# A change to a kernel

A Trainium2 kernel in raw Bass. Each change is traced through the code before it is run; then its result is given, and at the end why.

## The inputs

From the reference program:

~~~python
D_MODEL = 1024
BATCH = 1
SEQ = 256
DEPTH = 2
HEAD_DIM = 64
NSA_HEADS = 4
DIFF_HEADS = 4
FOX_HEADS = 8
NSA_WIDTH = NSA_HEADS * HEAD_DIM
DIFF_WIDTH = DIFF_HEADS * HEAD_DIM
FOX_WIDTH = FOX_HEADS * HEAD_DIM
MIX_WIDTH = NSA_WIDTH + DIFF_WIDTH + FOX_WIDTH
NSA_KV_HEADS = 1
NSA_GROUP = NSA_HEADS // NSA_KV_HEADS
NSA_BRANCHES = 3
CMP_BLOCK = 32
CMP_STRIDE = 16
CMP_HIDDEN = 256
SLC_BLOCK = 64
SLC_TOPK = 16
WINDOW = 512
DIFF_QK_DIM = HEAD_DIM // 2
DIFF_V_DIM = HEAD_DIM
D_FF = 2752
PLE_DIM = 256
ROPE_THETA = 10000.0
QUERY_BLOCK = 128
SLC_QUERY_BLOCK = 32
LN_EPS = 1e-5
NEG_BIG = -1e30
DEEPNORM_ALPHA = (2.0 * DEPTH) ** 0.25
DEEPNORM_BETA = (8.0 * DEPTH) ** -0.25
IN_SPLITS = (
    NSA_WIDTH,
    6 * NSA_KV_HEADS * HEAD_DIM,
    NSA_BRANCHES * NSA_HEADS,
    2 * DIFF_HEADS * DIFF_QK_DIM,
    2 * DIFF_HEADS * DIFF_QK_DIM,
    DIFF_HEADS * DIFF_V_DIM,
    FOX_WIDTH, FOX_WIDTH, FOX_WIDTH,
    FOX_HEADS,
)
IN_COLS = sum(IN_SPLITS)
N_MOD = 9
def setup_inputs(seed=0):
    out = dict(first_inputs(seed))
    for name, value in second_inputs(seed + 1).items():
        if name != "x":
            out[name + "_2"] = value
    return out
def setup_inputs(seed=0):
    import zlib
    import numpy as np
    out = dict(_drawn_inputs(seed))
    spreads = {}
    factors = {'fox_b_f': 51.448,
     'nsa_pos_k': 200.0,
     'nsa_pos_v': 200.0,
     'nsa_phi_k1': 28.798,
     'nsa_phi_k2': 28.361,
     'diff_lambda': 5.678,
     'diff_subln_g': 176.418,
     'ple_b_gate': 22.853,
     'conv_pw1_b_2': 8.0,
     'conv_dw_b_2': 6.09,
     'conv_ln_g_2': 3.005,
     'conv_ln_b_2': 8.0,
     'conv_pw2_b_2': 5.129,
     'attn_sink_2': 8.0,
     'nsa_phi_v1': 3.256,
     'nsa_phi_v2': 2.95}
    for name, (base, spread) in spreads.items():
        noise = np.random.default_rng([zlib.crc32(name.encode()), seed]).standard_normal(out[name].shape)
        drawn = base * np.exp(spread * noise) if base else spread * noise
        out[name] = __import__('jax').numpy.asarray(drawn.astype(out[name].dtype))
    for name, factor in factors.items():
        out[name] = (out[name] * factor).astype(out[name].dtype)
    return out
~~~

## The kernel

This version passes the check below. Parts that the changes do not touch are left out, as marked.

~~~python
import math
from contextlib import ExitStack
import numpy as np
import concourse.bass as bass
from concourse import mybir
P = 128
D = 1024
KT = D // P
S = 256
ST = S // P
DEPTH = 2
FF = 2816
FT = FF // P
Q = 512
RING = 11
STEPS = 11
LOOPS = FT // STEPS
AHEAD = 8
GROUPS = 18
NEG = -1e30
ALPHA = (2.0 * DEPTH) ** 0.25
CMP_BLOCK, CMP_STRIDE = 32, 16
NC = (S - CMP_BLOCK) // CMP_STRIDE + 1
HID = 256
# ... lines 25 to 30 stand in the diff
F32 = mybir.dt.float32
F32R = mybir.dt.float32r
ALU = mybir.AluOpType
ACT = mybir.ActivationFunctionType
AX = mybir.AxisListType
(T_CMP, T_KSLC, T_KWIN, T_FORGET, T_NQ, T_DQ, T_DK, T_FQ, T_FK) = (0, 1, 2, 3, 4, 6, 8, 10, 14)
PROJ_SCALE = [1.0, 1.0, 64 ** -0.5, 32 ** -0.5, 1.0, 64 ** -0.5, 64 ** -0.5, 1.0, 1.0]
V_SLC, V_WIN, V_DIFF, V_FOX, V_ALL = 0, 64, 128, 384, 896
def columns():
    widths = [("ident", P), ("swap64", P), ("swap32", P), ("swapax", P), ("mean", P), ("row_sel", 2), ("low", P), ("high", P),
              ("nsa_cos", S), ("nsa_sin", S), ("diff_cos", S), ("diff_sin", S), ("ax_cos", S), ("ax_sin", S),
              ("cmp_add", ST * NC), ("cmp_mul", ST * NC), ("kc_cos", NC), ("kc_sin", NC),
# ... lines 43 to 53 left out
def lay_constants(inp):
    place, width = columns()
    c = np.zeros((P, width), np.float32)
    def put(name, a, rows=slice(0, P)):
        s, w = place[name]
        c[rows, s:s + w] = a
# ... lines 60 to 86 left out
    seen = (ends[None, None, :] <= np.arange(S).reshape(ST, P).T[:, :, None])
# ... lines 88 to 117 left out
def stream():
    def ffn(key):
        for t in range(FT):
            if t % STEPS == 0:
                yield ("up", key, t, 8, False)
            elif t % STEPS > 1:
# ... lines 124 to 128 left out
    fills = [("ada", l, g, 8, True) for l in range(DEPTH) for g in range(GROUPS)][::-1]
    for l in range(DEPTH):
        yield from ffn(("ffn1", l))
        yield fills.pop()
# ... lines 133 to 140 left out
        yield fills.pop()
        yield from (("rows", ("w_out", l), t, 2, False) for t in range(KT - 2))
        yield ("rows", ("w_out", l), KT - 2, 4, False)
        yield fills.pop()
        yield from ffn(("ffn2", l))
        yield fills.pop()
# ... lines 147 to 150 left out
        if l == DEPTH - 1:
            yield fills.pop()
    for l in range(DEPTH):
        yield fills.pop()
        yield from ffn(("ffn1_2", l))
        yield fills.pop()
        if l == 0:
            for t in range(KT):
                for a in range(2):
                    yield ("up_half", ("conv", 0), (t, a), 2, False)
                    yield fills.pop()
            yield fills.pop()
            yield fills.pop()
            yield ("tile", ("pw2", 0), 0, 4, False)
            yield from (("tile", ("pw2", 0), t, 2, False) for t in range(2, KT))
            yield fills.pop()
        else:
# ... lines 168 to 170 left out
            for _ in range(LATE_FILLS):
                yield fills.pop()
            yield fills.pop()
            yield from tiles(("wo", 0), KT)
        yield from ffn(("ffn2_2", l))
    assert not fills
def raw_quarters():
    return [raw for _, _, _, n, raw in stream() for _ in range(n)]
def lay_weights(inp):
# ... lines 180 to 226 left out
    items = list(stream())
# ... lines 228 to 235 left out
    for kind, key, t, n, _ in items:
# ... lines 237 to 239 left out
        elif kind == "up_half":
# ... lines 241 to 243 left out
        elif kind in ("down", "rows"):
            w = once(kind, key, lambda: by_k(down(key) if kind == "down" else matrix(key)))
            parts = [w[:, i, a * Q:a * Q + Q] for a in range(2) for i in range(t, t + n // 2)]
        elif kind == "tile":
            w = once("tile", key, lambda: by_k(matrix(key)))
            parts = [w[:, 4 * a:4 * a + 4, i * P:i * P + P].reshape(P, -1) for a in range(2) for i in range(t, t + n // 2)]
        elif kind == "values":
            parts = [once("values", key, lambda: by_k(matrix(key)))[:, :, 2 * t * P:2 * t * P + 2 * P].reshape(P, -1)]
        elif kind == "ada":
            parts = [once("ada", key, lambda: by_k(inp["ada_w_2"][key]))[:, :, t * Q:t * Q + Q].reshape(P, -1)]
        elif kind == "phi":
            parts = [np.concatenate([inp[m][key].reshape(CMP_BLOCK, 64, HID).transpose(1, 0, 2)
                                     for m in ("nsa_phi_k1", "nsa_phi_v1")], axis=0).reshape(P, -1)[:, t * n * Q:(t + 1) * n * Q]]
        elif kind == "phi2":
            k2, v2 = by_k(inp["nsa_phi_k2"][key]), by_k(inp["nsa_phi_v2"][key])
            parts = [np.concatenate([k2, k2], axis=2).reshape(P, -1), np.zeros((P, Q - 2 * P), np.float32), v2.reshape(P, -1)]
        elif kind == "ple_p":
# ... lines 261 to 280 left out
    def __call__(self, sem, n=1):
# ... lines 282 to 285 left out
def build(nc, weights, consts, norms, x_in, tokens_in, ctx_in, out, n_quarters):
# ... lines 287 to 289 left out
    with ExitStack() as stack:
        def sb(name, shape, dt=F32):
            return stack.enter_context(nc.sbuf_tensor(name, shape, dt))
        def sem(name):
            return stack.enter_context(nc.semaphore(name))
        ps = stack.enter_context(nc.psum_tensor("ps", [P, 8, 512], F32))
# ... lines 296 to 309 left out
        mods = sb("mods", [P, NMOD, KT, 2])
# ... lines 311 to 358 left out
        square = hidden
# ... lines 360 to 367 left out
        def c(name, rows=slice(0, P)):
            s, w = place[name]
            return cst[rows, s:s + w]
# ... lines 371 to 384 left out
        normed_by_act = sem("normed_by_act")
        normed_by_dve = sem("normed_by_dve")
        x_turned = sem("x_turned")
        quarter_done = sem("quarter_done")
        high_ready = sem("high_ready")
        low_ready = sem("low_ready")
        silu_ready = sem("silu_ready")
        hidden_ready = sem("hidden_ready")
        h_high = sem("h_high")
        h_low = sem("h_low")
        z_ready = sem("z_ready")
        stat_ready = sem("stat_ready")
# ... lines 397 to 402 stand in the diff
        scaled_ready = sem("scaled_ready")
        norm_ready = sem("norm_ready")
        shifted = sem("shifted")
        in_ready = sem("in_ready")
        sig_ready = sem("sig_ready")
        res_ready = sem("res_ready")
        dve_step = sem("dve_step")
        act_step = sem("act_step")
        stored = sem("stored")
        result_ready = sem("result_ready")
        proj_ready = sem("proj_ready")
# ... lines 414 to 467 left out
        rows_turned = sem("rows_turned")
        cols_taken = sem("cols_taken")
# ... lines 470 to 499 left out
        def fills_before(l, n):
            return GROUPS * l + 6 * n + (4 if (n, l) != (2, 1) else 6)
        def has_fill(n, l):
            return (n, l) != (2, 1)
# ... lines 504 to 522 left out
        def pieces(T):
            return [(k, h, cols) for k in range(KT) for h, cols in enumerate(halves(T))]
# ... lines 525 to 560 left out
        def _(sp):
            def load(n, source):
                sp.dma_start(raw[:, n, :], source).then_inc(landed[n], 16)
            def slot_free(q, lap=None):
                before = q - RING
                if RAW[before]:
                    sp.wait_ge(quarter_done, before + 1 + RING)
                else:
                    n = sum(not a for a in RAW[:before + 1])
# ... lines 570 to 591 left out
        class PE:
            def __init__(self, pe):
# ... lines 594 to 596 left out
                self.fills = 0
                self.turns = 0
# ... lines 599 to 619 left out
            def quarter(self, lap=None):
                q, lo = self.q, self.split + 1
                assert not RAW[q]
# ... lines 623 to 626 left out
            def raw_quarter(self):
                q = self.q
                assert RAW[q]
# ... lines 630 to 634 left out
            def group(self, outs, T, lap=None, coming=None, halves=(0, 1)):
                for a in halves:
                    quarters = []
                    for i in range(4):
                        k = 4 * a + i
                        for n, (o, first) in enumerate(outs):
# ... lines 641 to 655 left out
            def ffn(self, T, rms=False):
# ... lines 657 to 687 left out
                        self.done(m)
                for _ in range(2):
                    pe.wait_ge(h_low, self.seen(h_low))
                for a in range(2):
                    two = [self.quarter(), self.quarter()]
                    for i in range(4):
                        d = 4 * a + i
                        for n, (h, lo) in enumerate(two):
                            w = (h[:, i * P:i * P + P], lo[:, i * P:i * P + P])
                            hs = split_at(FT - 2 + n, T)
                            m = self.mm3(y_tile(T, d), w, hs, False, n == 1, skip_group_check=True)
                            if i == 3:
# ... lines 700 to 706 stand in the diff
                    h, lo = lhs(f)
                    return self.mm3(ps[:, 4 + 2 * t + a, :], (h[:, rows], lo[:, rows]), w, first, last, skip_group_check=True)
                for f in range(n - 2):
                    ready(f)
                    for a in range(2):
                        w = self.quarter()
                        for t in range(ST):
                            m = product(t, a, f, w, f == 0, False)
                        self.done(m)
                ready(n - 2)
                ready(n - 1)
                w = [[self.quarter() for _ in range(2)] for _ in range(2)]
# ... lines 719 to 731 left out
            def power(self, T, bank, k):
                n = T // 4
                for j in range(4):
                    m = self.mm(ps[32 * j:32 * j + 32, bank, 0:n], c("mean")[:, 0:32], square[:, k, j * n:j * n + n], k == 0, k == KT - 1,
                                skip_group_check=True)
                if k == KT - 1:
                    m.then_inc(stat_ready, 1)
            def power_of(self, T, k):
                self.pe.wait_ge(sq_ready, self.seen(sq_ready))
                self.power(T, 0, k)
            def spread(self, T, bank):
                n = T // 4
                self.pe.wait_ge(recip_ready, self.seen(recip_ready))
                for part in range(2):
                    for half in range(2):
                        rows = slice(32 * (2 * half + part), 32 * (2 * half + part) + 32)
                        self.mm(ps[:, bank + half, part * n:part * n + n], c("mean", rows), std[rows, 0:n], True, True).then_inc(rstd_ready, 1)
# ... lines 749 to 757 stand in the diff
                if self.turns:
                    self.pe.wait_ge(cols_taken, self.turns)
                self.turns += 1
                self.pe.wait_ge(rows_taken, self.turns)
                for i in range(4):
                    m = self.mm(ps[:, bank, 2 * i:2 * i + 2], row_buf[:, i * P:i * P + P], c("row_sel"), True, True)
                m.then_inc(rows_turned, 1)
# ... lines 765 to 778 stand in the diff
                    self.mm(ps[:, bank, :], r(ident_r[:]), r(low_r[:].unsqueeze(1).broadcast_to([P, 4, P])), True, True, skip_group_check=True)
            def fills_out(self):
                if self.fills:
                    self.pe.wait_ge(rows_taken, self.fills)
                if self.turns:
                    self.pe.wait_ge(cols_taken, self.turns)
            def post_norm(self, scale, eps, g, b):
                pe, seen = self.pe, self.seen
                def turn(t, k):
                    at = k % 2 * S + t * P
                    return nc.tensor.transpose(ps[:, 4 + k // 2, at:at + P], tokens_block(t, k), c("ident"))
                self.fill(2, 3)
                pe.wait_ge(z_ready, seen(z_ready, 4))
                pe.wait_ge(normed_by_act, seen(normed_by_act))
                for k in range(KT):
                    turn(0, k)
                pe.wait_ge(normed_by_dve, seen(normed_by_dve))
                for k in range(KT):
                    if k == 4:
                        pe.wait_ge(normed_by_act, seen(normed_by_act))
                    m = turn(1, k)
                    if k % 2 == 1:
# ... lines 801 to 818 stand in the diff
                self.group([(ps[:, d, 0:S], True) for d in range(4)], S, coming=coming)
                w = [self.raw_quarter() for _ in range(4)]
                p = self.raw_quarter()
                for k in range(2):
                    for a in range(2):
                        for i in range(4):
                            d = 4 * a + i
                            m = self.mm(y_tile(S, d), w[2 * k + a][:, i * P:i * P + P], p[:, k * S:k * S + S], k == 0 and d % 2 == 0, k == 1,
                                        skip_group_check=True)
                        m.then_inc(quarter_done, 2 if k and a else 1)
                for d in range(4, KT):
                    self.pe.wait_ge(sig_ready, self.seen.now(sig_ready) + d - 3)
# ... lines 831 to 835 left out
            def mixer(self, l):
# ... lines 837 to 945 left out
                def scores(first):
# ... lines 947 to 953 left out
                    for m in range(2):
                        for n, (a, b) in enumerate(((high_at, high_at), (low_at, high_at), (high_at, low_at))):
                            for j in pair:
                                qt, kt, p0, wd, _, _ = JOBS[j][1][m]
                                rows = slice(p0, p0 + wd)
                                self.mm(ps[:, score_bank(j), m * S:m * S + kw], r(a(qt)[rows, 0, own]), r(b(kt)[rows, 0, 0:kw]),
                                        m == 0 and n == 0, False, skip_group_check=True)
                    for j in pair:
                        for m in range(2):
                            p0, wd, _, fh = JOBS[j][1][m][2:]
                            rows = slice(p0, p0 + wd)
                            if fh is not None:
                                self.mm(ps[:, score_bank(j), m * S:m * S + kw], r(pick_r[rows, fh:fh + 1].broadcast_to([64, P])), r(forget_r[rows, 0:kw]),
# ... lines 967 to 971 left out
                def blocks(j):
                    t, maps, _, _ = JOBS[j]
                    return [(m, kb, m * S + kb * P, v) for m, (_, _, _, _, v, _) in enumerate(maps) for kb in range(t + 1)]
                self.jobs(len(JOBS), 2, scores, blocks, lambda j, kb, v: val[:, kb, v:v + 64], lambda j: JOBS[j][0] + 1)
                pe.wait_ge(out_taken, seen.now(out_taken))
                self.stream(10)
# ... lines 978 to 981 left out
            def values(self, o, rows):
                for a in range(4):
                    h, lo = self.quarter()
                    for t in rows:
                        for i in range(2):
                            k = 2 * a + i
                            at = 256 * (t - rows[0])
# ... lines 989 to 991 left out
            def jobs(self, n, maps, scores, blocks, v_of, kbs):
                pe, seen = self.pe, self.seen
                e0, p0, o0 = seen.now(exp_done), seen.now(probs_t_ready), seen.now(out_taken)
                for j in range(n + 3):
# ... lines 996 to 999 left out
                    if 2 <= j <= n + 1:
# ... lines 1001 to 1004 left out
                        for i, (m, kb, at, v) in enumerate(blocks(a)):
                            o = nc.tensor.transpose(ps[:, 3 + a % 2, i * P:i * P + P], probs[:, a % 3, at:at + P], c("ident"))
                        o.then_inc(turned, 1)
                    if j >= 3:
# ... lines 1009 to 1012 left out
                        for i, (m, kb, at, v) in enumerate(blocks(a)):
                            o = self.mm(ps[:, 5 + a % 2, m * P:m * P + P], probs_t[:, a % 2, i * P:i * P + P],
                                        v_of(a, kb, v).unsqueeze(1).broadcast_to([P, 2, 64]), kb == 0, kb == kbs(a) - 1)
                        o.then_inc(out_ready, 1)
                seen(exp_done, maps * n), seen(probs_t_ready, n), seen(out_taken, n)
            def turn_heads(self):
                pe, seen = self.pe, self.seen
                pe.wait_ge(heads_whole, seen(heads_whole))
                for t in range(ST):
                    for b in range(2):
                        for i in range(4):
                            o = nc.tensor.transpose(ps[:, 2 * t + b, i * P:i * P + P], heads[:, t, (4 * b + i) * P:(4 * b + i) * P + P], c("ident"))
                        o.then_inc(heads_turned, 1)
                pe.wait_ge(in_ready, seen(in_ready, 4))
# ... lines 1027 to 1033 stand in the diff
                pe, seen = self.pe, self.seen
                coming = self.coming_input(512)
                for n in range(KT):
                    if n >= 2:
                        pe.wait_ge(conv_taken, seen.now(conv_taken) + n - 1)
                    for a in range(2):
                        self.group([(ps[:, 2 * (n % 2) + g, :], True) for g in range(2)], 512, coming=coming if n == 0 else None, halves=(a,))
                        self.fill(6, 7)
                seen(conv_taken, KT)
                self.fill(6, 7)
                self.fill(6, 7)
                for k in range(KT):
                    self.stat(512, 0, z_ready, conv_out, k)
                self.stream(12, 2)
                for k in range(KT):
                    if k % 2 == 0:
                        pe.wait_ge(sq_ready, seen(sq_ready))
                    self.power(512, 1, k)
                self.stream(6, 2)
                self.spread(512, 4)
                self.stream(14, 2)
                coming = self.coming_input(S)
                self.fills_out()
# ... lines 1057 to 1063 stand in the diff
                seen(in_ready, 2 * KT)
                self.group([(ps[:, 0, 0:S], True), (ps[:, 0, S:512], False)], S, coming=[i0 + 2 * k + 1 for k in range(KT)])
                pe.wait_ge(in_ready, seen.now(in_ready))
                for n in range(2, 10):
                    o = ps[:, n // 2, n % 2 * S:n % 2 * S + S] if n < 8 else ps[:, 4 + n % 2, :]
                    self.tile(o, S if n < 8 else 512)
                self.fills_out()
                for a in range(4):
                    h, lo = self.quarter()
                    for t in range(4):
                        for i in range(2):
                            k = 2 * a + i
# ... lines 1076 to 1089 left out
                def scores(first):
                    pair = (first, first + 1)
                    for n, (a, b) in enumerate(((zh, zh), (zl, zh), (zh, zl))):
                        for j in pair:
                            t, p, g, i = JOBS2[j]
                            rows = slice(64 * i, 64 * i + 64)
                            at = S * (4 * p + g) + t * P
                            self.mm(ps[:, score_bank(j), :], r(flat(a)[rows, at:at + P]), r(flat(b)[rows, 2048 + 512 * p:2048 + 512 * p + 512]),
                                    n == 0, False, skip_group_check=True)
                    for j in pair:
                        t = JOBS2[j][0]
                        self.mm(ps[:, score_bank(j), P:2 * P] if t == 0 else ps[:, score_bank(j), 0:P], r(ident_r[:]), r((low_r if t == 0 else high_r)[:]),
                                False, True, skip_group_check=True).then_inc(score_ready, 1)
                def v_of(j, kb, v):
                    t, p, g, i = JOBS2[j]
                    return v_at[:, kb, 64 * (2 * p + i):64 * (2 * p + i) + 64]
                self.jobs(len(JOBS2), 1, scores, lambda j: [(0, kb, kb * P, None) for kb in range(4)], v_of, lambda j: 4)
                self.fill(7, 4)
                self.turn_heads()
# ... lines 1109 to 1116 stand in the diff
            stages(PE(pe))
        class Act:
            def __init__(self, act):
                self.act, self.seen = act, Seen()
                self.by_tile = False
                self.q = 0
                self.s = 0
                self.n = 0
                self.fills = 0
                self.taken = 0
            def f(self, out, in_, func, **kw):
                return nc.scalar.activation(out, in_, func, **kw)
# ... lines 1129 to 1141 left out
            def ahead(self, n=0):
                while self.s < self.q + n + AHEAD:
                    self.high()
# ... lines 1145 to 1168 left out
            def ffn(self, T, rms=False):
# ... lines 1170 to 1172 left out
                self.take_rows()
# ... lines 1174 to 1195 left out
            def take_rows(self):
                if self.taken == self.fills:
                    return
                self.act.wait_ge(quarter_done, self.rows_at + RING)
                if self.taken:
                    self.act.wait_ge(rows_turned, self.taken)
                self.taken += 1
                self.f(row_buf[:], ps[:, self.rows_bank, :], ACT.Copy).then_inc(rows_taken, 1)
            def fill(self, rows=4, cols=6):
                self.take_rows()
                self.q += KT
                self.rows_at, self.rows_bank = self.q, rows
                self.fills += 1
            def root_first(self):
                self.f(spare[:], c("eps")[:, 0:1], ACT.Sqrt)
            def roots_of(self, T, bank):
                self.f(std[:, 0:T // 4], ps[:, bank, 0:T // 4], ACT.Sqrt, bias=c("eps")[:, 4:5], scale=1.0 / D).then_inc(std_ready, 1)
            def scaled(self, T, func, bias, splits):
# ... lines 1214 to 1219 stand in the diff
            def post_norm(self, scale, eps, g, b):
                act, seen = self.act, self.seen
                self.root_first()
                self.fill(2, 3)
                for t in range(ST):
                    act.wait_ge(moments_ready, seen(moments_ready))
                    self.f(root[:, t:t + 1], mean_var[:, t, 1:2], ACT.Sqrt, bias=c("eps")[:, eps:eps + 1]).then_inc(std_ready, 1)
                    act.wait_ge(unit_ready, seen(unit_ready))
                    own = tokens(t) if t == 0 else tokens(t, 2, 2)
                    self.f(own, own, ACT.Identity, bias=unit[:, t, 1:2], scale=unit[:, t, 0:1]).then_inc(normed_by_act, 1)
                for k in range(KT):
                    act.wait_ge(shifted, seen(shifted))
                    self.f(r(zh[:, k, 0:S]), x[:, k, 0:S], ACT.Copy).then_inc(norm_ready, 1)
                    if k < 2:
                        self.ahead(2 * k - 6)
                    if k == 2:
                        self.take_rows()
                    if k in (3, 5, 7):
                        self.ahead(k // 2 - 4)
                seen(in_ready, KT)
            def pre_norm(self, T, n, l):
                act, seen = self.act, self.seen
# ... lines 1242 to 1247 stand in the diff
                    if (n, l) != (0, 0) or k % 2 == 0:
                        act.wait_ge(res_ready, seen(res_ready, T // S if (n, l) != (0, 0) else 1))
                    self.f(square[:, k, 0:T], x[:, k, 0:T], ACT.Square).then_inc(sq_ready, 1)
                if self.by_tile:
                    self.q += 2 * KT
                    self.by_tile = False
                if has_fill(n, l):
                    self.fill(6, 7)
                elif self.taken < fills_before(l, n):
                    self.take_rows()
                self.ahead(-7 if T == 512 else -5)
# ... lines 1259 to 1269 stand in the diff
                self.take_rows()
                for d in range(KT):
                    if d < 4:
                        self.act.wait_ge(quarter_done, self.q + 5 + d + RING)
                        if d == 3:
                            self.q += 13
                            self.ahead(2)
                    else:
                        self.used(2)
                    self.f(square[:, d, 0:S], ps[:, d % 4, d // 4 * S:d // 4 * S + S], ACT.Sigmoid,
                           bias=c(f"ple_b{l}")[:, d:d + 1]).then_inc(sig_ready, 1)
                if l == DEPTH - 1:
                    self.fill()
            def mixer(self, l):
                act, seen = self.act, self.seen
                self.ahead(4)
                self.take_rows()
# ... lines 1287 to 1354 left out
                self.take_rows()
# ... lines 1356 to 1392 left out
            def conv(self):
# ... lines 1394 to 1407 left out
                for n in range(1, KT):
                    act.wait_ge(conv_taken, seen.now(conv_taken) + n + 1)
                    for t in range(SIDES[n]):
# ... lines 1411 to 1415 left out
                        if n == KT - 1:
                            if t in (2, 7):
                                self.fill(6, 7)
                            if t == 11:
                                self.take_rows()
# ... lines 1421 to 1426 left out
                        if t == 5:
                            self.take_rows()
# ... lines 1429 to 1438 left out
                for k in range(0, KT, 2):
                    act.wait_ge(dev_ready, seen(dev_ready))
                    self.f(square[:, k:k + 2, :], conv_out[:, k:k + 2, :], ACT.Square).then_inc(sq_ready, 1)
# ... lines 1442 to 1450 left out
            def attention(self):
# ... lines 1452 to 1472 left out
                self.take_rows()
# ... lines 1474 to 1481 left out
                self.take_rows()
                self.turn_heads()
                self.by_tile = True
            def finish(self):
                act, seen = self.act, self.seen
                self.root_first()
                for k in range(KT):
                    act.wait_ge(res_ready, seen(res_ready))
                    self.f(square[:, k, 0:S], x[:, k, 0:S], ACT.Square).then_inc(sq_ready, 1)
# ... lines 1491 to 1495 left out
        class Dve:
            def __init__(self, dve):
# ... lines 1498 to 1503 left out
                self.fills = 0
                self.taken = 0
# ... lines 1506 to 1526 left out
            def ahead(self, n=0):
                while self.s < self.q + n + AHEAD:
                    self.low()
# ... lines 1530 to 1577 left out
            def y_wait(self, T, d):
                if self.by_tile and self.paired and d < 2:
                    self.used(1 if d else 3)
                elif self.by_tile:
                    self.used(2 if T == 512 else 4)
                elif d % 4 == 3:
# ... lines 1584 to 1586 left out
            def take_cols(self, bank):
                if self.taken == self.fills:
                    return
                g = self.taken % GROUPS
                self.taken += 1
                self.dve.wait_ge(rows_turned, self.taken)
                nc.vector.tensor_copy(mods_raw[:].rearrange("p a k c -> p (a k c)")[:, 8 * g:8 * g + 8], ps[:, bank, 0:8]).then_inc(cols_taken, 1)
                if g % 2 == 1:
                    self.dve.wait_ge(cols_taken, self.taken)
                    self.modulation((self.taken - 1) // GROUPS, g // 2)
            def fill(self, rows=4, cols=6):
                self.take_cols(cols)
                self.q += KT
                self.fills += 1
            def filled(self):
                self.q += KT
                self.fills += 1
            def modulation(self, l, at):
                b = c(f"ada_b{l}")[:, at * KT:at * KT + KT].unsqueeze(2).broadcast_to([P, KT, 2])
                i = self.tt(mods[:, at], mods_raw[:, at], b, ALU.add)
                if at % 3 == 1:
                    self.link(i)
                    gn = c(f"norm_g{l}")[:, at // 3 * KT:at // 3 * KT + KT].unsqueeze(2).broadcast_to([P, KT, 2])
                    i = self.stt(mod_a[:, at // 3], mods[:, at], 1.0, gn, ALU.add, ALU.mult)
                elif at in (2, 8):
                    self.link(i)
                    i = self.ts(mods[:, at], mods[:, at], 0.5, None, ALU.mult)
                i.then_inc(mods_ready, 1)
            def tokens_wait(self):
                if self.norms == 0:
                    self.dve.wait_ge(tokens_landed, 16)
                elif self.norms % 3 == 0:
# ... lines 1619 to 1621 left out
            def post_norm(self, scale, eps, g, b):
                v, seen = self.dve, self.seen
                end = self.q + RING
                pending = self.taken < self.fills
# ... lines 1626 to 1628 left out
                def moments_of(t, a):
# ... lines 1630 to 1635 left out
                    self.stt(z, z, scale, y, ALU.mult, ALU.add).then_inc(z_ready, 1)
# ... lines 1637 to 1653 left out
                for m in range(KT + 1):
                    if m < KT:
                        if m % 2 == 0:
                            v.wait_ge(x_turned, seen(x_turned))
                        self.ts(x[:, m, 0:S], turned_x(m), g[:, m:m + 1], b[:, m:m + 1], ALU.mult, ALU.add).then_inc(shifted, 1)
                    if m >= 1:
# ... lines 1660 to 1665 left out
                        if k == 2 and pending:
                            self.take_cols(3)
                        if k in (3, 5, 7):
                            self.ahead(k // 2 - 4)
                self.ahead()
            def recip_of(self, T):
                self.dve.wait_ge(std_ready, self.seen(std_ready))
                nc.vector.reciprocal(std[:, 0:T // 4], std[:, 0:T // 4]).then_inc(recip_ready, 1)
            def pre_norm(self, T, n, l):
                v, seen = self.dve, self.seen
                if (n, l) == (0, 0):
                    v.wait_ge(ctx_landed, 16)
# ... lines 1678 to 1688 stand in the diff
                rstd = ps[:, 4:6, 0:T // 2]
                items = pieces(T)
                per = T // S
                for m in range(len(items) + 1):
                    if m < len(items):
                        k, h, cols = items[m]
                        if T == 512:
                            self.stt(wide[:, k, cols], x[:, k, cols], mod_a[:, n, k, h:h + 1], rstd[:, h], ALU.mult, ALU.mult).then_inc(scaled_ready, 1)
                        else:
                            self.stt(in_halves(wide[:, k, cols]), in_halves(x[:, k, cols]), mod_a[:, n, k, h:h + 1], rstd, ALU.mult, ALU.mult).then_inc(scaled_ready, 1)
                    if m >= 1:
                        k, h, cols = items[m - 1]
# ... lines 1701 to 1707 stand in the diff
                    self.take_cols(7)
                self.ahead()
            def ple(self, l):
                v, seen = self.dve, self.seen
                self.ahead()
                projected = self.q + 13 + RING
                for n in range(4):
                    self.ahead(4)
                    self.q += 9 if n == 1 else 4
                    v.wait_ge(sig_ready, seen(sig_ready, 2))
                    if n == 0:
                        v.wait_ge(quarter_done, projected)
                    self.link(self.tt(square[:, 2 * n:2 * n + 2, 0:S], square[:, 2 * n:2 * n + 2, 0:S], y_bank(n), ALU.mult))
                    self.tt(x[:, 2 * n:2 * n + 2, 0:S], x[:, 2 * n:2 * n + 2, 0:S], square[:, 2 * n:2 * n + 2, 0:S], ALU.add).then_inc(res_ready, 1)
# ... lines 1722 to 1724 left out
            def rotate(self, x2, bank, name):
# ... lines 1726 to 1731 left out
                self.tt(x2, x2, t, ALU.add).then_inc(rope_ready, 1)
                v.wait_ge(rope_ready, seen(rope_ready))
            def mixer(self, l):
# ... lines 1735 to 1739 left out
                nc.vector.tensor_reduce(lam_s[:, 0:2], lam_t[:].rearrange("p (a b) -> p a b", a=2), AX.X, ALU.add).then_inc(lam_in, 1)
# ... lines 1741 to 1755 left out
                for half in range(2):
                    rows = slice(64 * half, 64 * half + 64)
                    a = raw[rows, :]
                    window = bass.AP(a.tensor, a.offset, [list(a.ap[0]), [1, CMP_BLOCK], [CMP_STRIDE, NC]])
                    pos = c(f"pos{l}", rows).unsqueeze(2).broadcast_to([64, CMP_BLOCK, NC])
                    self.tt(block_kv[rows, :, NC * half:NC * half + NC], window, pos, ALU.add).then_inc(blocks_ready, 1)
                self.used(4)
                v.wait_ge(proj_ready, pr0 + 2)
                self.link(self.ts(fl[:, 3, :], proj[0:8, T_FORGET, :], c(f"fox_b{l}", slice(0, 8)), None, ALU.add))
# ... lines 1765 to 1773 left out
                nc.vector.tensor_tensor_scan(forget, fl[:, 3, :], fl[:, 3, :], 0.0, ALU.add, ALU.bypass).then_inc(forget_ready, 1)
                v.wait_ge(lam_act, seen(lam_act))
                self.link(self.stt(lam_s[:, 2:3], lam_s[:, 1:2], -lam_init, lam_s[:, 0:1], ALU.add, ALU.subtract))
# ... lines 1777 to 1803 left out
                self.tt(kc[:], kc[:], kc_t[:], ALU.add).then_inc(kc_ready, 1)
# ... lines 1805 to 1807 left out
                add = c("cmp_add").rearrange("p (t c) -> p t c", t=ST).unsqueeze(2).broadcast_to([P, ST, 2, NC])
                for i in range(2):
                    src = ps[:, 4 + i, 0:64].rearrange("p (t s c) -> p t s c", t=ST, s=2)[:, :, :, 0:NC]
                    self.link(self.tt(sc[:, :, i:4:2, 0:NC], src, add, ALU.add))
# ... lines 1812 to 1815 left out
                self.link(nc.vector.tensor_reduce(cmp_s[:], s3, AX.X, ALU.add))
# ... lines 1817 to 1844 left out
                def take(j, b):
# ... lines 1846 to 1859 left out
                    else:
# ... lines 1861 to 1863 left out
                        self.link(self.tt(dst, dst, half, ALU.add))
# ... lines 1865 to 1873 left out
                nc.vector.tensor_reduce(rms[:].rearrange("p (t h) -> p t h", t=ST), sq, AX.X, ALU.add).then_inc(rms_in, 1)
# ... lines 1875 to 1886 left out
            def turn_heads(self):
                v, seen = self.dve, self.seen
                for t in range(ST):
                    for b in range(2):
                        v.wait_ge(heads_ready, seen(heads_ready))
                        rows = slice(t * P, t * P + P)
                        self.tt(r(zl[:, 4 * b:4 * b + 4, rows]), ps[:, 2 * t + b, :].rearrange("p (k q) -> p k q", k=4),
                                zh[:, 4 * b:4 * b + 4, rows], ALU.subtract).then_inc(in_ready, 1)
# ... lines 1895 to 1911 left out
            def residual(self, T, g):
                v, seen = self.dve, self.seen
                assert self.taken >= GROUPS * (self.residuals // 3) + 2 * g + 2
                self.residuals += 1
                for k, h, cols in pieces(T):
                    if h == 0 and (T == 512 or k % 2 == 0):
                        self.y_wait(T, k if T == 512 else k + 1)
                    self.stt(x[:, k, cols], y_tile(T, k)[:, cols], mods[:, g, k, h:h + 1], x[:, k, cols], ALU.mult, ALU.add).then_inc(res_ready, 1)
                v.wait_ge(res_ready, seen(res_ready, KT * T // S))
            def conv(self):
# ... lines 1922 to 1927 left out
                def gate(n):
                    v.wait_ge(sig_ready, seen(sig_ready))
                    self.stt(conv_in[:, n, :, PAD:PAD + S], ps[:, 2 * (n % 2), :].rearrange("p (a s) -> p a s", a=2), c("pw1_b")[:, n:n + 1],
                             gated[:, n % 2, :].rearrange("p (a s) -> p a s", a=2), ALU.add, ALU.mult).then_inc(conv_taken, 1)
# ... lines 1932 to 1946 left out
                for n in range(KT):
# ... lines 1948 to 1950 left out
                    if n == 0:
                        self.link(self.ts(acc, conv_in[:, n, :, 0:S], w[:, n, 0:1], c("conv_b")[:, n:n + 1], ALU.mult, ALU.add))
# ... lines 1953 to 1955 left out
                    for t in range(first, TAPS):
                        last = t == TAPS - 1
                        i = self.stt(part if last else acc, conv_in[:, n, :, t:t + S], w[:, n, t:t + 1], part if n and t == first else acc, ALU.mult, ALU.add)
# ... lines 1959 to 1969 left out
                        if n >= KT - 2 and t == TAPS - 4 or n == 0 and t in (3, PAD - 1, 17, 24, TAPS - 1) or 0 < n < KT - 2 and t in (first + 6, TAPS - 4):
                            self.take_cols(7)
# ... lines 1972 to 1990 left out
                self.link(self.tt(cmp_s[:], c("pw2_b"), mods[:, 5, :, 0], ALU.mult))
                self.link(self.tt(cmp_m[:], c("pw2_b"), mods[:, 5, :, 1], ALU.mult))
                for k, h, cols in pieces(512):
                    i = self.ts(x[:, k, cols], x[:, k, cols], (cmp_s, cmp_m)[h][:, k:k + 1], None, ALU.add)
                self.link(i)
                self.by_tile = self.paired = True
            def low_by_pool(self, n):
                for q in range(self.q, self.q + n):
                    assert not RAW[q] and q >= self.s - n
# ... lines 2000 to 2002 left out
            def attention(self):
# ... lines 2004 to 2026 left out
                def take(j, b):
# ... lines 2028 to 2030 left out
                    self.link(self.tt(sums[:, j, 0:1], sums[:, j, 0:1], sink_e[:, j:j + 1], ALU.add))
# ... lines 2032 to 2047 left out
        def _(dve):
            stages(Dve(dve))
        @block.gpsimd
        def _(pool):
            pool.dma_start(x[:, :, S:512], tokens_in).then_inc(tokens_landed, 16)
            first = 0
            for kind, key, _, n, _ in stream():
                if key == ("conv", 0):
                    break
                first += n
            starts = [first + (2 + KT) * h for h in range(2 * KT)]
            def low_of(n, i):
# ... lines 2060 to 2065 stand in the diff
                pool.wait_ge(norm_gb_landed, 16 * (m + 1))
                for t in range(ST):
                    nc.gpsimd.tensor_tensor(tokens(t), tokens(t), norm_gb[:, 0], ALU.mult).then_inc(pool_step, 1)
                for t in range(ST):
                    pool.wait_ge(pool_step, ST * m + t + 1)
                    i = nc.gpsimd.tensor_tensor(tokens(t), tokens(t), norm_gb[:, 1], ALU.add)
# ... lines 2072 to 2077 stand in the diff
            for i in range(2):
                low_of(2, i)
            for n in range(1, KT):
                part = conv_out[:, n, :]
                for t in range(SIDES[n]):
                    at = side_before[n] + t
                    pool.wait_ge(side_product, at + 1)
                    if at:
                        pool.wait_ge(side_added, at)
                    if t == 0:
                        nc.gpsimd.tensor_scalar(part, side[:, at % 4, :], c("conv_b")[:, n:n + 1], None, ALU.add).then_inc(side_added, 1)
                    else:
                        nc.gpsimd.tensor_tensor(part, part, side[:, at % 4, :], ALU.add).then_inc(side_added, 1)
                    if t in (1, 2) and n < KT - 1:
                        low_of(n + 1, 1 + t)
# ... lines 2093 to 2098 stand in the diff
def kernel(**inputs):
    import concourse.bacc as bacc
    from concourse.bass_utils import run_bass_kernel_spmd
    inp = {k: np.asarray(v) for k, v in inputs.items()}
    weights = lay_weights(inp)
    n_quarters = weights.shape[0]
    arrays = {
        "weights": weights,
        "consts": lay_constants(inp),
        "norms": lay_norms(inp),
        "x_in": lay_rows(inp["x"]),
        "tokens_in": lay_tokens(inp["x"]),
# ... lines 2111 to 2119 left out
~~~

## The check

Each version is built for the chip and then run in the instruction-level simulator with its race detector on. The run must end, and the outputs must be finite and agree with the reference within bounds. A version can fail by a data race, a semaphore race, a deadlock, NaN or inf, wrong values, a read of memory that it has not written, or a refusal by the build. The simulator fills memory that was never written with NaN and refuses most reads of bytes that still belong to an earlier tile.

## Change 1, to the kernel above

~~~diff
--- before.py
+++ after.py
@@ -25,6 +25,7 @@
 TAPS = 31
 SIDES = (0, 7, 9, 9, 9, 9, 9, 13)
 LATE_FILLS = 3
+SUMMED = 6
 PAD = (TAPS - 1) // 2
 NMOD = 9
 PITCH = 32
@@ -397,6 +398,7 @@
         y_ready = sem("y_ready")
         dev_ready = sem("dev_ready")
         sq_ready = sem("sq_ready")
+        power_summed = sem("power_summed")
         std_ready = sem("std_ready")
         recip_ready = sem("recip_ready")
         rstd_ready = sem("rstd_ready")
@@ -700,7 +702,6 @@
                                 self.done(m)
                         if i < 3 and (T == 512 or d % 2 == 1):
                             m.then_inc(y_ready, 1)
-                        self.follow(T, d)
             def rows_product(self, n, lhs, ready):
                 def product(t, a, f, w, first, last):
                     rows = slice(t * P, t * P + P)
@@ -749,9 +750,14 @@
                     if part == 0:
                         self.pe.wait_ge(rstd_ready, self.seen.now(rstd_ready) + 2)
                 self.seen(rstd_ready, 4)
-            def follow(self, T, d):
-                if d >= 2:
-                    self.power_of(T, d - 2)
+            def summed_power(self, T, early=False):
+                self.seen(sq_ready, SUMMED)
+                self.pe.wait_ge(power_summed, self.seen(power_summed, SUMMED - 1))
+                self.power(T, 0, 0)
+                if early:
+                    self.turn_rows(2)
+                for k in range(SUMMED, KT):
+                    self.power_of(T, k)
             def turn_rows(self, bank):
                 if self.turns == self.fills:
                     return
@@ -765,14 +771,14 @@
             def fill(self, rows=4, cols=6):
                 self.turn_rows(cols)
                 self.fill_rows(rows)
-            def fill_rows(self, rows):
+            def fill_rows(self, rows, ks=range(KT)):
                 if self.fills == 0:
                     self.pe.wait_ge(cs_ready, 1)
-                for k in range(KT):
+                for k in ks:
                     w = self.raw_quarter()
                     strip = slice(32 * (k % 4), 32 * (k % 4) + 32)
                     self.done(self.mm(ps[strip, rows, :], cs[:, k, :], w, k < 4, k >= 4))
-                self.fills += 1
+                self.fills += KT - 1 in ks
             def stream(self, n, bank=5):
                 self.pe.wait_ge(masks_ready, 3)
                 for _ in range(n):
@@ -801,18 +807,26 @@
                         m.then_inc(x_turned, 1)
                 self.stream(4, 0)
             def pre_norm(self, T, n, l):
-                for k in range(KT) if (n, l) == (0, 0) else (6, 7):
-                    self.power_of(T, k)
+                early = has_fill(n, l) and self.turns < fills_before(l, n)
+                if not has_fill(n, l) and self.turns < fills_before(l, n):
+                    self.turn_rows(3)
+                if (n, l) == (0, 0):
+                    self.turn_rows(7)
+                    for k in range(KT):
+                        self.power_of(T, k)
+                else:
+                    self.summed_power(T, early)
                 if has_fill(n, l):
-                    self.turn_rows(7)
-                elif self.turns < fills_before(l, n):
-                    self.turn_rows(3)
-                assert self.turns >= fills_before(l, n)
-                self.stream(2, 1)
+                    self.fill_rows(6, range(0, 6))
+                else:
+                    self.stream(4, 1)
                 self.spread(T, 4)
                 if has_fill(n, l):
-                    self.fill_rows(6)
-                self.stream(4 if has_fill(n, l) else 12, 1)
+                    self.fill_rows(6, range(6, KT))
+                    if not early and (n, l) != (0, 0):
+                        self.turn_rows(7)
+                assert self.turns >= fills_before(l, n)
+                self.stream((4 if early else 1) if has_fill(n, l) else 12, 1)
             def ple(self, l):
                 coming = self.coming_input(S)
                 self.fills_out()
@@ -1027,7 +1041,6 @@
             def square_product(self, T, coming=None):
                 for d in range(KT):
                     self.tile(y_tile(T, d), T, coming=coming if d == 0 else None)
-                    self.follow(T, d)
             def residual(self, T, g):
                 pass
             def conv(self):
@@ -1057,7 +1070,6 @@
                 self.group([(y_tile(512, d), True) for d in range(2)], 512, coming=coming)
                 for d in range(2, KT):
                     self.tile(y_tile(512, d), 512)
-                    self.follow(512, d)
             def attention(self):
                 pe, seen = self.pe, self.seen
                 i0 = seen.now(in_ready)
@@ -1109,8 +1121,7 @@
                 self.fills_out()
                 self.square_product(S)
             def finish(self):
-                for k in (6, 7):
-                    self.power_of(S, k)
+                self.summed_power(S)
                 self.spread(S, 4)
         @block.tensor
         def _(pe):
@@ -1214,6 +1225,8 @@
                 for n, (k, h, cols) in enumerate(pieces(T)):
                     self.act.wait_ge(scaled_ready, self.seen(scaled_ready))
                     self.f(r(zh[:, k, cols]), self.src[:, k, cols], func, bias=bias(k, h)).then_inc(norm_ready, 1)
+                    if n == 1:
+                        self.take_rows()
                     if n in splits:
                         self.ahead(splits.index(n) - 4)
                 self.seen(in_ready, len(pieces(T)))
@@ -1242,6 +1255,7 @@
                 if (n, l) == (0, 0):
                     act.wait_ge(ctx_landed, 16)
                 self.root_first()
+                self.take_rows()
                 for k in range(KT):
                     if self.by_tile:
                         self.ahead(min(2 * k + 6, 2 * KT + 2))
@@ -1259,11 +1273,9 @@
                 act.wait_ge(stat_ready, seen(stat_ready))
                 self.roots_of(T, 0)
                 self.ahead(-5)
-                self.take_rows()
-                self.ahead(-4)
                 act.wait_ge(mods_ready, 9 * l + 3 * n + 1)
                 self.src = wide
-                self.scaled(T, ACT.Identity, lambda k, h: mods[:, 3 * n, k, h:h + 1], (1, 4, 7, 10) if T == 512 else (0, 2, 4, 6))
+                self.scaled(T, ACT.Identity, lambda k, h: mods[:, 3 * n, k, h:h + 1], (3, 5, 7, 10) if T == 512 else (0, 2, 4, 6))
                 self.ahead()
             def ple(self, l):
                 self.ahead()
@@ -1678,11 +1690,11 @@
                 early = self.taken < fills_before(l, n)
                 if has_fill(n, l):
                     self.filled()
+                if early:
+                    self.take_cols(2 if has_fill(n, l) else 3)
+                assert self.taken >= fills_before(l, n)
                 self.recip_of(T)
-                if early:
-                    self.take_cols(7 if has_fill(n, l) else 3)
-                assert self.taken >= fills_before(l, n)
-                self.ahead(-7 if T == 512 else -5)
+                self.ahead(-6 if T == 512 else -5)
                 v.wait_ge(mods_ready, 9 * l + 3 * n + 2)
                 v.wait_ge(rstd_ready, seen(rstd_ready, 4))
                 seen(stat_ready)
@@ -1701,7 +1713,7 @@
                         v.wait_ge(norm_ready, seen(norm_ready))
                         self.stt(r(zl[:, k, cols]), wide[:, k, cols], mods[:, 3 * n, k, h:h + 1], zh[:, k, cols], ALU.add, ALU.subtract).then_inc(in_ready, 1)
                         if k == 0 and h == per - 1:
-                            self.ahead(-4)
+                            self.ahead(-5 if T == 512 else -4)
                         if k in (1, 3, 5, 7) and h == per - 1:
                             self.ahead(k // 2 - 4)
                 if has_fill(n, l) and not early:
@@ -2060,6 +2072,12 @@
                 q = starts[2 * n + i // 2] + i % 2
                 pool.wait_ge(high_ready, sum(not a for a in RAW[:q + 1]))
                 nc.gpsimd.tensor_tensor(r(low[:, q % RING, :]), raw[:, q % RING, :], high[:, q % RING, :], ALU.subtract).then_inc(low_ready, 1)
+            def sum_squares(T, before, norms_before):
+                for k in range(1, SUMMED):
+                    pool.wait_ge(sq_ready, before + k + 1)
+                    if k > 1:
+                        pool.wait_ge(power_summed, norms_before * (SUMMED - 1) + k - 1)
+                    nc.gpsimd.tensor_tensor(square[:, 0, 0:T], square[:, 0, 0:T], square[:, k, 0:T], ALU.add).then_inc(power_summed, 1)
             for m in range(2 * DEPTH):
                 pool.wait_ge(shifted, KT * (m + m // 2 + 1))
                 pool.dma_start(norm_gb[:].rearrange("p a b c -> p (a b c)"), norms[m]).then_inc(norm_gb_landed, 16)
@@ -2072,6 +2090,7 @@
                 i.then_inc(tokens_ready, 1)
             pool.wait_ge(shifted, KT * 3 * DEPTH)
             pool.dma_start(x[:, :, S:512], ctx_in).then_inc(ctx_landed, 16)
+            sum_squares(512, KT, 0)
             pool.wait_ge(low_ready, sum(not a for a in RAW[:starts[2]]))
             for i in range(4):
                 low_of(1, i)
@@ -2093,6 +2112,9 @@
                 if n < KT - 2:
                     low_of(n + 2, 0)
                     low_of(n + 2, 1)
+            squares = 2 * KT + KT // 2
+            for m, T in enumerate((512, 512, 512, S, S)):
+                sum_squares(T, squares + KT * m, m + 1)
             pool.wait_ge(result_ready, 1)
             pool.dma_start(out, wide[:, :, 0:S]).then_inc(stored, 16)
             pool.wait_ge(stored, 16)
~~~

### Trace

1. Hunks in order.
- `SUMMED = 6` and a new semaphore `power_summed` are added.
- PE `ffn`, `square_product` and the conv tail lose `self.follow`. `follow` becomes `summed_power`: bank 0, with an optional `turn_rows(2)`.
- `fill_rows` takes a range `ks`.
- PE `pre_norm` is reordered over banks 0, 1, 2, 3, 4-5, 6 and 7.
- `finish` uses `summed_power`.
- Act: `scaled` gains `take_rows` at n == 1, `pre_norm` gains one before the squares and loses one after the roots, and the splits change.
- DVE: `take_cols` moves before `recip_of`, to bank 2 or 3, and the `ahead` depths change.
- Pool: `sum_squares` adds `square[:, 1..5]` into `square[:, 0]`, with six calls.

2. Does Pool wait for the right `sq_ready` counts? Act gives 8 per norm and 4 in conv (`range(0, KT, 2)`). Norm (0,0) ends at 8. The first call has `before` = 8, so k = 1 waits for 10 and k = 5 for 14. Norm (1,0) ends at 16 and conv at 20, and `squares = 2 * KT + KT // 2` is 20. The five later calls start at 20, 28, 36, 44 and 52, for (2,0), (0,1), (1,1), (2,1) and finish, with T = 512, 512, 512, S, S. The counts fit the stream order.

3. Pool reads back its own sum. For k > 1 it waits for `norms_before * (SUMMED - 1) + k - 1`; in the last call k = 5 waits for 5·5+4 = 29, which is the previous add. The Trainium skill warns that consecutive GpSimd instructions are no barrier between cores; this wait supplies one. For k = 1 the operands are Act's squares, covered by `sq_ready`. Operands are SBUF, which GpSimd may access.

4. Does PE read a finished sum? `summed_power` waits for `power_summed` at +5, then `power(T, 0, 0)` starts the group with k == 0. Then `seen(sq_ready, SUMMED)` followed by `power_of` gives waits +7 and +8, and k == 7 closes the group and signals `stat_ready`. Squares 1 to 5 enter only through the sum, so the value is the same total. Act writes `square` again only after `stat_ready`, which follows Pool's reads. No unordered access remains here.

5. Bank 0 formerly took powers during the y products. Now the power starts after six squares. Each square waits on `res_ready`, which follows DVE's read of that y tile. For T = 512 bank 0 belongs to tile 0, so it is free.

6. `turn_rows(2)` when early: the sum requires squares 0 to 5, so tile 2 has been read from bank 2. DVE uses the same condition and `take_cols(2)`. Fill counts: the visible second phase has 1+1+16+2+1 = 21 pops for l = 0 and 1+1+3+1 = 6 for l = 1, which leaves 9 of 36 for the first phase. At (1,0), fills = 10 and turns = 9, below `fills_before(0, 1)` = 10: early on both engines. DVE then takes the tenth before `recip_of`. PE issues that turn before powers 6 and 7, without needing DVE's reciprocal, so there is no cycle.

7. Not early: at (2,0), fills = 29 and turns = 28, and `fills_out` has required 28 columns and 29 rows. PE fills k 0..5, spreads, fills 6 and 7, then calls `turn_rows(7)`, which needs 29 rows: present. Act's `take_rows` at n == 1 waits for the whole fill and `rows_turned` 29. Both precede on PE without `norm_ready`, so Act is released. DVE takes bank 7 at the end. Norms (0,1) and (1,1) repeat this with turns 29→30 and 30→31.

8. The split fill: k 0..3 open four strips of bank 6, k 4 and 5 close strips 0 and 1, and 6 and 7 close strips 2 and 3 after `spread`. `spread` writes banks 4 and 5, and start flags clear only their own bank, so the partial sums survive. `self.fills += KT - 1 in ks` parses as `7 in ks`: False, then True. Bank 6 is free because `power_of` of k = 7 precedes.

9. At (2,1), `turn_rows(3)` now comes before any square. Bank 3 last held turned heads; PE waited for `in_ready` before `square_product(S)`, and S tiles lie in banks 4 to 7 (the gates in `ple` fill 0 to 3). Rows 36 are taken by Act's `take_rows` before `turn_heads`. DVE takes bank 3. `stream(4, 1)` writes bank 1, also free.

10. At (0,0), `turn_rows(7)` now precedes the powers. Could DVE still be reading `y_bank(3)`, bank 7, in `ple`? Act's new `take_rows` does not itself wait for `res_ready`. `turn_rows` also waits for `cols_taken >= self.turns` = 8. The last `ple` fill by default uses columns bank 6, which itself held y tiles. DVE's matching `fill()` call lies in left-out lines 1722-1724, after the n loop. If it is there, the eighth `cols_taken` comes from a DVE instruction behind the bank 7 read; the Trainium skill gives the VectorE queue as strict FIFO. No printed line shows that call, so this is the weakest point. The columns then written are taken by DVE's closing `take_cols(7)`, as (0,0) is not early (8 ≥ 4).

11. Ring depth: let q follow the fill and q0 = q − 8. DVE `ahead(-6)` reaches quarter q+1, whose slot was that of q0−2, already consumed. Act's `ahead(-5)` has split up to q+2. DVE's first in-loop `ahead(-5)` needs q+2: present. Its next, after item 3, needs q+3, and Act supplies that at n = 3 under the new splits. Items 7, 11 and 15 need Act's n = 5, 7 and 10. Each is earlier. Act's `take_rows` at n == 1 comes first and depends only on PE.

12. Weighing: the riskiest new access is the bank 7 write at (0,0), closed by `self.pe.wait_ge(cols_taken, self.turns)` together with DVE order, subject to left-out lines. Counts, banks and the sum chain close on printed lines. The forecast is a pass, with a bank race as the remaining risk.

Verdict before the run: it passes the check (chance of passing: 75 in 100).

### Result

The version passed the check.

## Why change 1 passed

A near version failed with a data race:

~~~text
PsumBankConflict: PSUM bank conflict (core 0): PE WRITE(ps) and the earlier DVE READ(ps) both use PSUM bank 6, partitions 0-31, and nothing orders them: the earlier instruction is DVE instruction #1485 and engine PE is only synchronized with DVE instructions through #1484.
Prior Instruction I-27285 : DVE TensorCopy wait:S[rows_turned]>=8 out=[dt.float32@mods_raw_set+56:[[144, 128], [1, 8]]] in=[dt.float32@ps_set+3072:[[4096, 128], [1, 8]]]  update:S[cols_taken]++1
[cut]
~~~

From that version to this one:

~~~diff
--- before.py
+++ after.py
@@ -812,4 +812,5 @@
                     self.turn_rows(3)
                 if (n, l) == (0, 0):
+                    self.turn_rows(7)
                     for k in range(KT):
                         self.power_of(T, k)
@@ -823,5 +824,5 @@
                 if has_fill(n, l):
                     self.fill_rows(6, range(6, KT))
-                    if not early:
+                    if not early and (n, l) != (0, 0):
                         self.turn_rows(7)
                 assert self.turns >= fills_before(l, n)
~~~

The weak place is PSUM bank 6 at norm (0,0). The change moves `self.fill_rows(6, range(0, 6))` ahead of `self.spread(T, 4)`, whose `recip_ready` wait would otherwise put PE behind DVE. The fill that ends `ple` has `cols=6`, so the eighth set of columns lies in bank 6 until DVE's copy reads it. Of DVE's own updates the squares wait for none later than `res_ready`, and `ple`'s last such update precedes that copy. `power_of` therefore does not order the read.

What does is `self.turn_rows(7)` in the (0,0) branch, before the powers: with `self.turns` at 8 it runs `self.pe.wait_ge(cols_taken, self.turns)`, and the copy itself raises `cols_taken` to 8.

The near version made that call only after the fill. Its message names DVE #1485, a copy with `rows_turned>=8` into `mods_raw_set+56` (8·7, the eighth set) out of bank 6, with PE synchronized only through #1484. The PE instruction is cut; it is likely the first product of the early part, k = 0, strip 0-31.

The deciding rule, two engines on one bank and quadrant must be ordered, is in the message and in the Trainium skill's PSUM page. The kernel before the change turned the rows first and filled bank 6 after `spread`.

On a chip. No chip run of this version is shown, and a pass in the simulator leaves that open.

The trace in hindsight. The forecast was right. Step 10 found the deciding line, `cols_taken >= self.turns` = 8, but used it for bank 7 and `y_bank(3)`; the near run shows that it guards bank 6.

Step 8 is false for (0,0): "Bank 6 is free because `power_of` of k = 7 precedes". That wait covers Act's squares, which there follow at most `res_ready`, not DVE's eighth column copy; the `cols_taken` wait for 8 frees the bank. Step 12 carries the slip on: it names the bank 7 write as the riskiest access and counts the banks as closed, although step 8's argument leaves the bank 6 fill open.

Step 10 rested on the left-out DVE `fill()` in `ple`. The near message shows the copy of the eighth columns from bank 6, and the pass settles that doubt for the simulator.

To carry over. When a matmul fill is moved ahead of a wait, list every earlier reader of its PSUM bank, small column copies included, and name the wait that puts PE behind the last reader.
